# A change to a kernel

A Trainium2 kernel in raw Bass. Each change is traced through the code before it is run; then its result is given, and at the end why.

## The inputs

From the reference program:

~~~python
D_MODEL = 1024
BATCH = 1
SEQ = 1024
DEPTH = 1
DEC_BATCH = 8
DEC_SEQ = 1
PAST_LEN = 8192
PAGE_SIZE = 128
D_MIX = D_MODEL
D_HGRN = D_MIX // 2
D_S5 = D_MIX - D_HGRN
HGRN_HEAD_DIM = 128
HGRN_HEADS = D_HGRN // HGRN_HEAD_DIM
HGRN_CHUNK = 64
S5_GROUP_CH = 16
S5_GROUPS = D_S5 // S5_GROUP_CH
S5_STATE = 64
D_FF = ((8 * D_MODEL // 3 + 127) // 128) * 128
CONV_W = 3
D_IN_PROJ = 4 * D_HGRN + D_S5
ALPHA = (2 * DEPTH) ** 0.25
BETA = (8 * DEPTH) ** -0.25
LN_EPS = 1e-5
RMS_EPS = 1e-6
F_FLOOR = 1e-20
kernel_name = "hymba_hgrn2_s5_convffn_deepnorm_step"
~~~

The reference program's inputs, by name, type and shape:

~~~text
x_prompt: float32 [1, 1024, 1024]
x_sample: float32 [8, 1, 1024]
state_hgrn: float32 [1, 8, 4, 128, 128]
state_s5_re: float32 [1, 8, 32, 64]
state_s5_im: float32 [1, 8, 32, 64]
cache_ffn_conv: float32 [1, 8, 2, 5632]
w_in: float32 [1, 1024, 2560]
hgrn_lb_logits: float32 [1, 512]
hgrn_norm_g: float32 [1, 128]
s5_lambda_re: float32 [1, 32, 64]
s5_lambda_im: float32 [1, 32, 64]
s5_log_dt: float32 [1, 32]
s5_b_re: float32 [1, 32, 64, 16]
s5_b_im: float32 [1, 32, 64, 16]
s5_c_re: float32 [1, 32, 16, 64]
s5_c_im: float32 [1, 32, 16, 64]
s5_d: float32 [1, 512]
w_glu: float32 [1, 512, 512]
w_out: float32 [1, 1024, 1024]
ln1_g: float32 [1, 1024]
ln1_b: float32 [1, 1024]
w_ffn_up: float32 [1, 1024, 5632]
ffn_conv_w: float32 [1, 3, 5632]
ffn_conv_b: float32 [1, 5632]
w_ffn_down: float32 [1, 2816, 1024]
ln2_g: float32 [1, 1024]
ln2_b: float32 [1, 1024]
~~~

## The kernel

This version passes the check below. Parts that the changes do not touch are left out, as marked.

~~~python
import concourse.bass as bass
from concourse import mybir
from contextlib import ExitStack
F32 = mybir.dt.float32
F32R = mybir.dt.float32r
ALU = mybir.AluOpType
ACT = mybir.ActivationFunctionType
P = 128
D = 1024
KD = D // P
TP = 1024
NS = 8
T = TP + NS
NB = 3
CW = T // NB
# ... lines 16 to 18 left out
FF = 2816
JT = FF // P
G = 32
GC = G // HEADS
PR = GC // 2
SS = 64
L = 8
NL = TP // L
# ... lines 27 to 32 left out
PARTS = [(0, 4), (4, 4), (8, 4), (12, 5), (17, 5)]
NK = max(n for _, n in PARTS)
# ... lines 35 to 40 left out
U_N, F_N, GLU_N, OUT_N, FFN_N = 0, 4, 16, 20, 22
# ... lines 42 to 44 left out
HELD = 2 * NB
LAST_BANKS = [3 * m + b for m, b in LAST[:HELD]]
# ... lines 47 to 52 left out
DIRECT = (14, 15)
# ... lines 54 to 79 left out
def order():
    o, queue = [], []
    def unit(n, parts=None):
        last = len(rows_of(n)) - 1
# ... lines 84 to 94 left out
    def before(*step):
        while queue and step not in o:
# ... lines 97 to 107 left out
        elif step in ("a+", "b+"):
# ... lines 109 to 113 left out
        elif step in ("kt", "kv", "o"):
            o.append((step, h - 1))
        elif step in ("f0", "f1", "f2"):
# ... lines 117 to 152 left out
        elif step in ("zh", "zl"):
# ... lines 154 to 219 left out
def bank_uses():
# ... lines 221 to 234 left out
        elif s[0] in parts:
            names += [s + (x,) for x in parts[s[0]]]
    return {name: (i % 2, i // 2) for i, name in enumerate(names)}
USES = bank_uses()
AHEAD_BANK = USES[("ms", HEADS - 1, 1)][0]
def out_bank(i):
    return i % 6 if i else 6 + AHEAD_BANK
# ... lines 242 to 253 stand in the diff
        out += [("up", j0), ("down", q)] + [("up", j) for j in range(j0 + 1, j0 + nk)]
    return out + [("last", len(PARTS) - 1)]
STAGES = stages()
# ... lines 257 to 266 stand in the diff
def piece_count(j, name):
    return len(PIECES) * (j - PLAIN) + PIECES.index(name) + 1
def mix_count(j, name):
    return len(MIXES) * (j - PLAIN) + MIXES.index(name) + 1
def part_of(j):
    return max(q for q, (j0, _) in enumerate(PARTS) if j0 <= j)
def load_numbers():
    out, n = {}, FFN_N
    for kind, j in STAGES:
# ... lines 276 to 284 left out
    kind, j, x = w
# ... lines 286 to 290 left out
def slot_users():
    before, user = {}, {}
# ... lines 293 to 303 left out
        self.eng, self.own, self.count, self.last = eng, own, {}, None
# ... lines 305 to 313 left out
        self.last = (sem, self.count[key])
# ... lines 315 to 319 left out
def layer(nc, xT, w_units, w_v, w_glu, w_out, w_up, w_dn, s5q, s5p, dskip, lbl, normg, lnp, convp, s0, cache_old,
          yT, hp, s5st, cache_new, hs, cache_row0):
    ctx = ExitStack()
    with ctx:
        def sb(name, shape, dt=F32, c=ctx):
            return c.enter_context(nc.sbuf_tensor(name, shape, dt))
        def sem(name):
            return ctx.enter_context(nc.semaphore(name))
        XH, XL = sb("XH", [P, KD, T], F32R), sb("XL", [P, KD, T], F32R)
        raw = [sb(f"raw{i}", [P, KD * P]) for i in range(2)]
        wh = [sb(f"wh{i}", [P, KD * P], F32R) for i in range(2)]
        p0 = ExitStack()
        WS = [sb(f"WS{i}", [P, KD * P], F32, p0) for i in range(2)]
        p0.close()
        wl = [sb(f"wl{i}", [P, KD * P], F32R) for i in range(2)]
# ... lines 335 to 340 left out
        psum = ctx.enter_context(nc.psum_tensor("psum", [P, 8, 512], F32))
# ... lines 342 to 353 left out
        E = sb("E", [P, 2, PR, NL], F32, pa)
# ... lines 355 to 376 left out
        FZ, Q, SG, K, QP, DP, SC = ([even[x], odd[x]] for x in ("FZ", "Q", "SG", "K", "QP", "DP", "SC"))
# ... lines 378 to 390 left out
        TR = sb("TR", [P, KD, T], F32R, p2)
        p2.close()
        R = sb("R", [P, KD, T])
# ... lines 394 to 400 left out
        AH, AL = sb("AH", [P, NK, T], F32R), sb("AL", [P, NK, T], F32R)
# ... lines 402 to 408 left out
        hb = [sb(f"hb{i}", [P, T]) for i in range(2)]
        sqacc = sb("sqacc", [P, NB - 1, CW])
        cp = [sb(f"cp{i}", [P, 20]) for i in range(2)]
        uscr = nc.dram_tensor("uscr", [HEADS, P, T], F32).ap()
        fscr = nc.dram_tensor("fscr", [3 * HEADS, P, T], F32).ap()
# ... lines 414 to 417 left out
        def sems(names):
            return (sem(x) for x in names.split())
# ... lines 420 to 422 left out
        hi_done, lo_done = sems("hi_done lo_done")
# ... lines 424 to 426 left out
        act_own, dve_own, pool_own = sems("act_own dve_own pool_own")
        small_in, consts, dconsts, lbd, lbe = sems("small_in consts dconsts lbd lbe")
        row_in = [sem(f"row_in{i}") for i in range(KD)]
        w0_in, w0_hi, w0_lo = sems("w0_in w0_hi w0_lo")
        x_hi, x_lo = sems("x_hi x_lo")
        wv_hi, wv_lo, x_used = sems("wv_hi wv_lo x_used")
        st_out = [sem(f"st_out{i}") for i in range(3)]
        prm_in, (lam_in, u_in, t_in) = two("prm_in"), sems("lam_in u_in t_in")
        p_dt, p_e, p_ang, p_sin, wb_ready, ca_ready, k_ready = sems("p_dt p_e p_ang p_sin wb_ready ca_ready k_ready")
        h5_ready, ys_out, s5_full, s5_out = sems("h5_ready ys_out s5_full s5_out")
        fq_in, (sg_in, s0_in, hp_saved, hs_saved) = two("fq_in"), sems("sg_in s0_in hp_saved hs_saved")
        sig_done, sg_done, kf_ready, qp_ready, lv_ready = sems("sig_done sg_done kf_ready qp_ready lv_ready")
        sf_ready, sq_ready, rms_e, o_full, o_out = sems("sf_ready sq_ready rms_e o_full o_out")
        vs_out, vb_in, sn_ready = sems("vs_out vb_in sn_ready")
        y_in = [sem(f"y_in{i}") for i in range(HEADS)]
        g_hi, g_lo = sems("g_hi g_lo")
        z_ready, z_hi, z_lo, m_hi, m_lo = sems("z_ready z_hi z_lo m_hi m_lo")
        oa_in = [sem(f"oa_in{i}") for i in range(HEADS - 1)]
        wo_in = [sem(f"wo_in{m}") for m in range(2, KD)]
        wo_hi, wo_lo, out_done, out_evac = sems("wo_hi wo_lo out_done out_evac")
        acc1, mean1, xc1, sq1, sq1_low, sq1_high = sems("acc1 mean1 xc1 sq1 sq1_low sq1_high")
        var1, rstd1, t1, x1_hi, x1_lo, y_out = sems("var1 rstd1 t1 x1_hi x1_lo y_out")
        last_done, last_evac = sems("last_done last_evac")
        racc2, mean2, xc2, sq2, sq_used = sems("racc2 mean2 xc2 sq2 sq_used")
        var2, rstd2, t2, y_ready = sems("var2 rstd2 t2 y_ready")
# ... lines 452 to 458 stand in the diff
        t_sum, t_hi, t_lo = sems("t_sum t_hi t_lo")
        block = ctx.enter_context(nc.Block())
        def banks(slot):
            return psum[:, 3 * slot:3 * slot + 3, 0:CW]
# ... lines 463 to 485 left out
        def half(buf, slot):
            return buf[slot // 2][:, HW * (slot % 2):HW * (slot % 2) + HW]
        def raw_half(x):
            i = int(x[2]) - 1
            return raw[int(x[1]) - 1][:, HW * i:HW * i + HW]
        def in_raw(n):
            return loaded[n % 2], 16 * (n // 2 + 1)
        def used(w):
            kind, j, x = w
            if kind == "combo":
                return group_done, group_count(j, [g for g, c in GROUPS if c == x][-1])
            if kind == "tile":
                return tile_done, 2 * (j - 1) + x + 1
            return down_done, KD * j + x + 1
        def full(j, s):
# ... lines 501 to 506 stand in the diff
            return buf[:, k0:k0 + KH, blk(b)]
        T_SRC = {"T1": (0, 0), "T2": (KH, 1), "T4": (KH, 0), "T3": (0, 1)}
        def t_sums(x):
# ... lines 510 to 512 left out
        def t_high(x):
            return {"T1": rows(TR, 0, 2), "T2": rows(TR, KH, 2), "T3": rows(XH, 0, 1), "T4": rows(XL, 0, 1)}[x]
# ... lines 515 to 523 left out
        def _(sp):
            def load_weights(n, slot, src, width):
                if not isinstance(n, int) or n >= 2:
                    sp.wait_ge(lo_done, n - 1)
                sp.dma_start(raw[slot][:, 0:width], src).then_inc(loaded[slot], 16)
# ... lines 529 to 532 left out
            def store_unit(n):
                sp.wait_ge(*evacuated(n))
                dst = uscr[n] if n < F_N else fscr[n - F_N]
                sp.dma_start(dst, st[n % 3][:, 0:T]).then_inc(st_out[n % 3], 16)
# ... lines 537 to 556 left out
            for src, dst in ((lbl, lbt[:, 0, :]), (normg, ng[:, :]), (lnp, ln_sb[:, :, :]), (dskip, dk[:, :])):
                sp.dma_start(dst, src).then_inc(small_in, 16)
# ... lines 559 to 569 left out
            for step in ORDER:
                kind, c = step[0], step[1]
                if kind == "unit":
                    if c < DIRECT[0]:
                        store_unit(c)
                    if c + 3 < FFN_N:
                        src, width = static_source(c + 3)
# ... lines 577 to 594 left out
                elif kind == "hp_load":
# ... lines 596 to 599 left out
                    for i, dst in enumerate((FZ, Q)):
                        n = unit_of(i, c)
                        if n not in DIRECT:
                            sp.wait_ge(*stored(n % 3, n + 1))
                            sp.dma_start(dst[c % 2][:, :], fscr[n - F_N]).then_inc(fq_in[c % 2], 16)
# ... lines 605 to 654 left out
                        sp.dma_start(R[:, m, :], xT[m]).then_inc(row_in[m], 16)
            def raw_used(kind, j, x):
# ... lines 657 to 668 stand in the diff
                n = LOAD[w]
                raw_used(*by_load[n - 2])
                if kind == "up":
                    src, width = w_up[2 * j + x], KD * P
                else:
                    j0, nk = PARTS[j]
                    src, width = w_dn[x, :, j0 * P:(j0 + nk) * P], nk * P
                sp.dma_start(raw[n % 2][:, 0:width], src).then_inc(loaded[n % 2], 16)
# ... lines 677 to 680 left out
            def store_cache(j):
                for s in range(2):
                    sp.wait_ge(*full(j, s))
                    sp.dma_start(cache_new[2 * j + s], ub[s][:, TP:2 + T]).then_inc(cache_out[s], 16)
# ... lines 685 to 699 left out
            for s in range(2):
                weights_in(("up", 1, s))
            for b0, b1 in ((0, 2), (2, NB)):
                sp.wait_ge(x1_hi, KD * b1)
                for m in range(KD):
# ... lines 705 to 719 stand in the diff
                        weights_in(("down", nxt[1], 2))
                        weights_in(("down", nxt[1], 3))
                elif kind == "down":
                    for m in range(KD):
                        if m < KD // 2:
                            weights_in(("down", j, m + 4))
                        elif m < KD // 2 + 2:
                            weights_in(("up", nxt[1], m - KD // 2))
                        residual_out(j, m)
                        if m + 2 < KD:
                            residual_in(j, m + 2)
                else:
                    for i in range(2):
                        sp.wait_ge(rs_out[i], 16 * (KD // 2) * j)
                    sp.wait_ge(group_done, group_count(JT - 1, "P7"))
                    for m in range(KD):
                        sp.dma_start(R[:, m, :], rscr[m]).then_inc(row_in[m], 16)
                    for m in range(2, KD):
                        weights_in(("last", j, m))
                        if m == 3:
                            store_cache(JT - 1)
# ... lines 741 to 749 left out
            for s in range(2):
                sp.wait_ge(cache_out[s], 16 * JT)
        @block.scalar
        def _(act):
# ... lines 754 to 783 left out
            for step in ORDER:
                kind, c = step[0], step[1]
                if kind == "unit":
# ... lines 787 to 790 left out
                    if c < GLU_N:
                        if c in DIRECT:
# ... lines 793 to 796 left out
                            dst = (Q, SG)[c - DIRECT[0]][1][:, :]
                        else:
# ... lines 799 to 802 left out
                            dst = st[c % 3][:, 0:T]
# ... lines 804 to 921 left out
            def hi(w):
                kind, j, x = w
                for u in BEFORE[w]:
                    if u == ("tile", 0, 0) or u == ("tile", 0, 1):
                        act.wait_ge(mm_done, FFN_N + u[2] + 1)
                    else:
                        act.wait_ge(*used(u))
                if kind == "combo" and x[0] == "A":
                    act.wait_ge(*in_raw(LOAD["up", j, int(x[1]) - 1]))
                    dst, src = half(wh, COMBOS.index(x)), raw_half(x)
                elif kind == "combo":
                    act.wait_ge(w_sum, SUM_COUNT[w])
                    i = COMBOS.index(x)
                    dst, src = half(wh, i), half(WS, i)
                elif kind == "tile":
                    act.wait_ge(*in_raw(LOAD["up", j, x]))
                    dst, src = wh[2 * j + x][:, :], raw[x][:, :]
                else:
                    act.wait_ge(*in_raw(LOAD[w]))
                    n = PARTS[j][1] * P
                    dst, src = wh[x % 4][:, 0:n], raw[x % 2][:, 0:n]
                act.activation(dst, src, ACT.Copy).then_inc(w_hi, 1)
# ... lines 944 to 971 left out
            def evacuate_tile(j, s):
                if j:
                    act.wait_ge(tile_done, 2 * (j - 1) + s + 1)
                    act.wait_ge(conv_done, 2 * (j - 1) + s + 1)
                    act.wait_ge(cache_out[s], 16 * j)
                    act.wait_ge(a_lo, j)
# ... lines 978 to 983 left out
                act.activation(b3(hb[s][:, :]), banks(s), ACT.Identity, scale=cp[s][:, 2:3], bias=cp[s][:, 3:4]).then_inc(h_full[s], 1)
            def take(j, name, group, s, b, bank):
                act.wait_ge(group_done, group_count(j, group))
                act.wait_ge(conv_done, 2 * (j - 1) + s + 1)
                act.activation(ubb(s, b), psum[:, bank, 0:CW], ACT.Copy).then_inc(piece, 1)
# ... lines 989 to 996 stand in the diff
                act.activation(hb[1][:, :], hb[1][:, :], ACT.Silu).then_inc(silu_done, 1)
            def gated_hi(j):
                q = part_of(j)
# ... lines 1000 to 1002 left out
                act.activation(AH[:, j - PARTS[q][0], :], hb[0][:, :], ACT.Copy).then_inc(a_hi, 1)
            def high(x):
                act.wait_ge(t_sum, 4)
                act.wait_ge(r_saved[1], 16 * KD)
                if x in ("T3", "T4"):
                    act.wait_ge(tile_done, 2 * (PLAIN - 1))
                act.activation(t_high(x), t_sums(x), ACT.Copy).then_inc(t_hi, 1)
# ... lines 1010 to 1013 left out
            for (kind, j), before, nxt in zip(STAGES[1:], STAGES, STAGES[2:] + [None]):
                todo = weights_of(nxt) if nxt else []
                if kind == "up" and j < PLAIN:
                    silu(j - 1)
                    gated_hi(j - 1)
                    for w in todo[:2]:
                        hi(w)
                    evacuate_tile(j, 0)
                    for w in todo[2:6]:
                        hi(w)
                    evacuate_tile(j, 1)
                    for w in todo[6:]:
# ... lines 1026 to 1067 stand in the diff
                        hi(("down", j, m))
                    for w in todo:
                        hi(w)
                else:
                    silu(JT - 1)
                    gated_hi(JT - 1)
                    act.wait_ge(group_done, group_count(JT - 1, "F1"))
                    for m in range(2, KD):
                        act.wait_ge(*in_raw(LOAD["last", j, m]))
                        n = PARTS[j][1] * P
                        act.activation(XH[:, m, 0:n], raw[m % 2][:, 0:n], ACT.Copy).then_inc(w_hi, 1)
            exp_and_ln()
            for s in range(2):
                act.wait_ge(cache_out[s], 16 * JT)
            act.wait_ge(a_lo, JT)
# ... lines 1083 to 1098 left out
        def _(pool):
# ... lines 1100 to 1142 left out
            for b in range(NB):
                acc = hb[1][:, blk(b)]
                for m in range(1, KD - 1):
# ... lines 1146 to 1151 left out
                    summed = me(pool.tensor_tensor(acc, R[:, 0, blk(b)] if m == 1 else acc, R[:, m, blk(b)], ALU.add),
                                acc1 if m == KD - 2 else None)
                    if b and m == 2:
                        for k in range(1, 5):
                            add_squares_x1(b - 1, k)
            for k in range(1, 5):
# ... lines 1158 to 1211 stand in the diff
                pool.tensor_tensor(a, square(KD * b) if m == 1 else a, square(KD * b + m), ALU.add).then_inc(sq_used, 1)
                pool.wait_ge(sq_used, (KD - 1) * b + m)
            for b in range(NB):
                acc = hb[1][:, blk(b)]
# ... lines 1216 to 1228 left out
        def _(pe):
# ... lines 1230 to 1259 left out
            for step in ORDER:
# ... lines 1261 to 1304 left out
                elif kind == "s5_k":
                    pe.wait_ge(ca_ready, c + 1)
                    u = [Use((kind, c, q)) for q in range(2)]
                    for r in range(PR):
                        for i in range(2):
                            for q in range(2):
                                lo = SS * q
# ... lines 1312 to 1337 left out
                elif kind == "s5_y":
                    pe.wait_ge(h5_ready, c + 1)
                    pe.wait_ge(t_in, 16 * L * (c + 1))
                    for q in (step[2],):
                        u = [Use((kind, c, q + e)) for e in range(2)]
                        for n, pair in enumerate(zip(Y_GROUPS[q], Y_GROUPS[q + 1])):
# ... lines 1344 to 1346 left out
                            for i in range(2):
                                for e, g in enumerate(pair):
                                    r, lo = g // 2, SS * e
# ... lines 1350 to 1425 left out
            def mean_x1(b):
# ... lines 1427 to 1431 left out
                nc.tensor.matmul(psum[:, 6, 0:CW], ones_ln[:, :], R[:, KD - 1, blk(b)], start=False, stop=True).then_inc(mean1, 1)
            def variance_x1(b):
# ... lines 1434 to 1438 left out
                nc.tensor.matmul(psum[:, 7, 0:CW], ones_ln[:, :], sqacc[:, 1, :], start=False, stop=True).then_inc(var1, 1)
            for bank in range(2):
                pe.wait_ge(free[bank], sum(1 for b, k in USES.values() if b == bank))
# ... lines 1442 to 1471 left out
            def three(bank, w, k, xh, xl, start, stop, go_on=False):
                w_h, w_l = w
                for p_, (a, x) in enumerate(((w_h, xh), (w_h, xl), (w_l, xh))):
                    ins = nc.tensor.matmul(psum[:, bank, 0:CW], a[:, k * P:(k + 1) * P], x, start=(start and p_ == 0), stop=(stop and p_ == 2),
                                           skip_group_check=go_on)
# ... lines 1477 to 1483 stand in the diff
                        for b in range(NB):
                            last = three(3 * s + b, w, k, XH[:, k, blk(b)], XL[:, k, blk(b)], k == 0, k == KD - 1)
                    last.then_inc(tile_done, 1)
            def sources(name, k):
                if name in ("P4", "P5", "P6", "P7"):
                    x = {"P4": "T4", "P5": "T1", "P6": "T2", "P7": "T3"}[name]
                    return t_high(x)[:, k, :], t_low(x)[:, k, :]
                k0, b = {"P1": (0, 0), "P2": (KH, 0), "P3": (KH, 1), "E0": (0, 2), "E1": (KH, 2), "F0": (0, 2), "F1": (KH, 2)}[name]
                return XH[:, k0 + k, blk(b)], XL[:, k0 + k, blk(b)]
            def up_pair(j, before):
# ... lines 1494 to 1504 stand in the diff
                    elif name == "E0":
                        if before[0] == "down":
                            pe.wait_ge(down_evac, KD * (before[1] + 1))
                        elif e:
                            pe.wait_ge(piece, piece_count(j - 1, "E"))
                        else:
                            for s in range(2):
                                pe.wait_ge(h_full[s], PLAIN)
                    elif name == "P6":
# ... lines 1514 to 1546 stand in the diff
                    for k in range(nk):
                        for b in range(NB):
                            last = three(3 * (m % 2) + b, (wh[m % 4], wl[m % 4]), k, AH[:, k, blk(b)], AL[:, k, blk(b)], k == 0, k == nk - 1)
                    last.then_inc(down_done, 1)
            for (kind, j), before in zip(STAGES[1:], STAGES):
                if kind == "up" and j < PLAIN:
                    plain_pair(j)
                elif kind == "up":
# ... lines 1555 to 1558 left out
            def group(i, ks):
                m, b = LAST[i]
                bank = LAST_BANKS[i % HELD]
# ... lines 1562 to 1569 left out
            def mean(b):
# ... lines 1571 to 1573 left out
                nc.tensor.matmul(psum[:, 6, 0:CW], ones_ln[:, :], hb[1][:, blk(b)], start=True, stop=False)
                pe.wait_ge(*evacuated_last(KD - 1, b))
                nc.tensor.matmul(psum[:, 6, 0:CW], ones_ln[:, :], R[:, KD - 1, blk(b)], start=False, stop=True).then_inc(mean2, 1)
            def variance(b):
                pe.wait_ge(sq_used, (KD - 1) * (b + 1))
                if b:
                    pe.wait_ge(rstd2, b)
                nc.tensor.matmul(psum[:, 7, 0:CW], ones_ln[:, :], sqacc[:, b, :], start=True, stop=True).then_inc(var2, 1)
# ... lines 1582 to 1592 stand in the diff
            for i in range(HELD):
                group(i, [nk - 1])
# ... lines 1595 to 1601 stand in the diff
                    mean(b - 1)
                if b and m == 7:
                    variance(b - 1)
            mean(NB - 1)
            pe.wait_ge(rstd2, NB - 1)
            for m in range(KD):
                pe.wait_ge(sq2, KD * (NB - 1) + m + 1)
                last = nc.tensor.matmul(psum[:, 7, 0:CW], ones_ln[:, :], square(KD * (NB - 1) + m), start=(m == 0), stop=(m == KD - 1))
# ... lines 1610 to 1613 left out
        def _(dve):
# ... lines 1615 to 1629 left out
            def powers(A, top):
                m, n = 1, A.shape[2]
                while m < top:
                    w = min(m, top - m)
                    src = A[:, :, :, 1:1 + w]
# ... lines 1635 to 1885 left out
            def lo(n):
                dve.wait_ge(hi_done, n + 1)
                if n == LO_BEGIN:
                    dve.wait_ge(lo_done, LO_BEGIN)
                w = static_source(n)[1] if n < FFN_N else KD * P
                me(TT(wl[n % 2][:, 0:w], raw[n % 2][:, 0:w], wh[n % 2][:, 0:w].bitcast(F32), ALU.subtract), lo_done)
# ... lines 1892 to 1976 left out
            def scale_x1(b):
                def low(m):
                    dve.wait_ge(x1_hi, KD * b + m + 1)
                    me(TT(XL[:, m, blk(b)], R[:, m, blk(b)], XH[:, m, blk(b)].bitcast(F32), ALU.subtract), x1_lo)
# ... lines 1981 to 2010 left out
            def combine(dst, a, b_, op):
                dve.tensor_tensor(dst, a, b_, op).then_inc(t_sum, 1)
            def low(x, count):
                dve.wait_ge(t_hi, count)
                dve.tensor_tensor(t_low(x), t_sums(x), t_high(x).bitcast(F32), ALU.subtract).then_inc(t_lo, 1)
            def combine_rows():
                b11, b12, b21, b22 = rows(R, 0, 0), rows(R, 0, 1), rows(R, KH, 0), rows(R, KH, 1)
                dve.wait_ge(r_saved[0], 16 * KD)
                combine(b11, b12, b11, ALU.subtract)
                combine(b12, b22, b12, ALU.subtract)
# ... lines 2021 to 2027 stand in the diff
                    if u == ("tile", 0, 0) or u == ("tile", 0, 1):
                        dve.wait_ge(mm_done, FFN_N + u[2] + 1)
# ... lines 2030 to 2049 stand in the diff
                dve.wait_ge(cp_in[s], 16 * (j + 1))
                h_, u_, w = hb[s], ub[s], cp[s]
                STT(h_[:, 0:TP], u_[:, 1:1 + TP], w[:, 1:2], h_[:, 0:TP], ALU.mult, ALU.add)
                STT(h_[:, TP:T], w[:, 12:20], w[:, 1:2], h_[:, TP:T], ALU.mult, ALU.add).then_inc(h0_ready, 1)
                dve.wait_ge(h0_ready, 2 * j + s + 1)
                STT(h_[:, 0:TP], u_[:, 0:TP], w[:, 0:1], h_[:, 0:TP], ALU.mult, ALU.add)
                STT(h_[:, TP:T], w[:, 4:12], w[:, 0:1], h_[:, TP:T], ALU.mult, ALU.add).then_inc(conv_done, 1)
            def gate(j):
                dve.wait_ge(silu_done, j + 1)
                TT(hb[0][:, :], hb[0][:, :], hb[1][:, :], ALU.mult).then_inc(a_ready, 1)
            def c11(j):
# ... lines 2061 to 2109 stand in the diff
                    for m in range(KD):
                        dve.wait_ge(down_done, KD * j + m + 1)
                        dve.wait_ge(rs_in[m % 2], 16 * (KD // 2 * j + m // 2 + 1))
                        r = b3(RS[m % 2][:, :])
                        if j == 0:
# ... lines 2115 to 2126 stand in the diff
                    dve.wait_ge(*evacuated_last(m, b))
                    me(TT(R[:, m, blk(b)], R[:, m, blk(b)], psum[:, 6, 0:CW], ALU.subtract), xc2)
            def scale(b):
                dve.wait_ge(rstd2, b + 1)
                for m in range(KD):
                    dve.wait_ge(xc2, KD * b + m + 1)
                    me(TT(R[:, m, blk(b)], R[:, m, blk(b)], hb[0][:, blk(b)], ALU.mult), t2)
# ... lines 2134 to 2145 left out
def _layout(x_prompt, x_sample, state_hgrn, state_s5_re, state_s5_im, cache_ffn_conv, w_in, hgrn_lb_logits, hgrn_norm_g,
# ... lines 2147 to 2154 left out
    up = [t + JT * s for t in range(JT) for s in range(2)]
# ... lines 2156 to 2175 left out
def kernel(**inputs):
# ... lines 2177 to 2188 left out
    down = [2 * t + s for s in range(2) for t in range(JT)]
# ... lines 2190 to 2195 left out
~~~

## The check

Each version is built for the chip and then run in the instruction-level simulator with its race detector on. The run must end, and the outputs must be finite and agree with the reference within bounds. A version can fail by a data race, a semaphore race, a deadlock, NaN or inf, wrong values, a read of memory that it has not written, or a refusal by the build. The simulator fills memory that was never written with NaN and refuses most reads of bytes that still belong to an earlier tile.

## Change 1, to the kernel above

~~~diff
--- before.py
+++ after.py
@@ -242,12 +242,13 @@
 KH = KD // 2
 HW = KH * P
 PLAIN = 2
-COMBOS = ("A11", "A12", "S2", "S1", "S4", "A21", "S3", "A22")
-SUMS = ("S1", "S2", "S4", "S3")
-GROUPS = [("P1", "A11"), ("E0", "A11"), ("E1", "A12"), ("P6", "S2"), ("P2", "A12"), ("P4", "A22"),
-          ("P5", "S1"), ("P3", "S4"), ("F0", "A21"), ("P7", "S3"), ("F1", "A22")]
-PIECES = ("P1", "E", "U2", "U4", "C22", "F")
-MIXES = ("C11", "W", "C12", "D", "C21")
+COMBOS = ("A11", "A12", "S2", "S3", "S1", "A21", "S4", "A22")
+PREPARED = ("A11", "A12", "S3", "S1", "A21", "S2", "S4", "A22")
+SUMS = ("S3", "S2", "S1", "S4")
+GROUPS = [("P1", "A11"), ("E0", "A11"), ("E1", "A12"), ("P6", "S2"), ("P2", "A12"), ("P7", "S3"),
+          ("P5", "S1"), ("F0", "A21"), ("P3", "S4"), ("F1", "A22"), ("P4", "A22")]
+PIECES = ("P1", "E", "U2", "U4", "C12", "F")
+MIXES = ("C11", "C22", "C21")
 def stages():
     out = [("up", j) for j in range(PARTS[0][1])]
     for q, (j0, nk) in enumerate(PARTS[1:]):
@@ -257,10 +258,11 @@
 def weights_of(stage):
     kind, j = stage
     if kind == "up":
-        return [("tile", j, s) for s in range(2)] if j < PLAIN else [("combo", j, x) for x in COMBOS]
+        return [("tile", j, s) for s in range(2)] if j < PLAIN else [("combo", j, x) for x in PREPARED]
     return [(kind, j, m) for m in range(KD)]
 JOBS = [w for st in STAGES[1:] for w in weights_of(st)]
-W_COUNT = {w: i + 1 for i, w in enumerate(JOBS)}
+HI_COUNT = {w: i + 1 for i, w in enumerate(JOBS)}
+LO_COUNT = {w: i + 1 for kinds in (("combo",), ("tile", "down", "last")) for i, w in enumerate(w for w in JOBS if w[0] in kinds)}
 SUM_COUNT = {("combo", j, x): len(SUMS) * (j - PLAIN) + i + 1 for j in range(PLAIN, JT) for i, x in enumerate(SUMS)}
 def group_count(j, name):
     return len(GROUPS) * (j - PLAIN) + [g for g, _ in GROUPS].index(name) + 1
@@ -452,7 +454,7 @@
         cp_in, cache_out = two("cp_in"), two("cache_out")
         halo, u_full, h0_ready, conv_done, silu_done = sems("halo u_full h0_ready conv_done silu_done")
         a_ready, a_hi, a_lo, row0_out = sems("a_ready a_hi a_lo row0_out")
-        w_hi, w_lo, w_sum = sems("w_hi w_lo w_sum")
+        w_hi, c_lo, w_lo, w_sum = sems("w_hi c_lo w_lo w_sum")
         tile_done, group_done, down_done, piece, mix = sems("tile_done group_done down_done piece mix")
         h_full, rs_in, rs_out = two("h_full"), two("rs_in"), two("rs_out")
         down_evac, r_saved = sem("down_evac"), two("r_saved")
@@ -501,6 +503,8 @@
             if j < PLAIN:
                 return u_full, 2 * j + s + 1
             return piece, piece_count(j, "EF"[s])
+        def low_done(w):
+            return (c_lo if w[0] == "combo" else w_lo), LO_COUNT[w]
         def ubb(s, b):
             return ub[s][:, 2 + CW * b:2 + CW * b + CW]
         def rows(buf, k0, b):
@@ -657,12 +661,12 @@
                 if kind == "up" and j == 0:
                     sp.wait_ge(lo_done, FFN_N + x + 1)
                 elif kind == "up" and j < PLAIN:
-                    sp.wait_ge(w_lo, W_COUNT["tile", j, x])
+                    sp.wait_ge(*low_done(("tile", j, x)))
                 elif kind == "up":
-                    sp.wait_ge(w_lo, W_COUNT["combo", j, ("A12", "A22")[x]])
-                    sp.wait_ge(w_sum, SUM_COUNT["combo", j, "S3"])
+                    sp.wait_ge(*low_done(("combo", j, ("A12", "A22")[x])))
+                    sp.wait_ge(w_sum, SUM_COUNT["combo", j, ("S4", "S1")[x]])
                 else:
-                    sp.wait_ge(w_lo, W_COUNT[kind, j, x])
+                    sp.wait_ge(*low_done((kind, j, x)))
             by_load = {n: w for w, n in LOAD.items()}
             def weights_in(w):
                 kind, j, x = w
@@ -705,15 +709,11 @@
                     sp.dma_start(rscr[m][:, CW * b0:CW * b1], R[:, m, CW * b0:CW * b1]).then_inc(r_saved[b0 // 2], 16)
             for (kind, j), nxt in zip(STAGES[1:], STAGES[2:] + [None]):
                 if kind == "up":
+                    weights_in((nxt[0], nxt[1], 0))
                     conv_params(j, 0)
-                    if nxt[0] == "up":
-                        weights_in(("up", nxt[1], 0))
-                        weights_in(("up", nxt[1], 1))
-                    else:
-                        weights_in((nxt[0], nxt[1], 0))
-                        weights_in((nxt[0], nxt[1], 1))
+                    store_cache(j - 1)
+                    weights_in((nxt[0], nxt[1], 1))
                     conv_params(j, 1)
-                    store_cache(j - 1)
                     if nxt[0] == "down":
                         residual_in(nxt[1], 0)
                         residual_in(nxt[1], 1)
@@ -989,8 +989,8 @@
             def tap(j, s):
                 act.wait_ge(cp_in[s], 16 * (j + 1))
                 act.wait_ge(a_lo, j)
-                act.wait_ge(piece, piece_count(j, ("U4", "F")[s]))
-                act.wait_ge(mix, mix_count(j, ("C12", "C21")[s]))
+                act.wait_ge(piece, piece_count(j, ("C12", "F")[s]))
+                act.wait_ge(mix, mix_count(j, ("C11", "C21")[s]))
                 act.activation(hb[s][:, :], ub[s][:, 2:2 + T], ACT.Identity, scale=cp[s][:, 2:3], bias=cp[s][:, 3:4]).then_inc(h_full[s], 1)
             def silu(j):
                 act.wait_ge(conv_done, 2 * j + 2)
@@ -1026,42 +1026,40 @@
                         hi(w)
                 elif kind == "up":
                     bank = 6 + (j - PLAIN) % 2
-                    prev = before if before[0] == "up" else None
                     take(j, "P1", "P1", 0, 0, bank)
-                    if j == PLAIN:
-                        high("T4")
-                    act.wait_ge(cache_out[0], 16 * j)
-                    take(j, "E", "E1", 0, 2, 3)
-                    if prev:
-                        silu(j - 1)
                     if j == PLAIN:
                         high("T3")
                     if nxt[0] == "up":
                         hi(todo[0])
+                    act.wait_ge(cache_out[0], 16 * j)
+                    take(j, "E", "E1", 0, 2, 4)
+                    if before[0] == "up":
+                        silu(j - 1)
                     take(j, "U2", "P6", 1, 0, bank)
                     gated_hi(j - 1)
+                    if j == PLAIN:
+                        high("T4")
                     hi(todo[1] if nxt[0] == "up" else todo[0])
-                    take(j, "U4", "P5", 0, 1, bank)
                     if nxt[0] == "up":
                         hi(todo[2])
-                        hi(todo[3])
+                    take(j, "U4", "P5", 1, 1, bank)
+                    if nxt[0] == "up":
+                        for w in todo[3:6]:
+                            hi(w)
                     else:
                         hi(todo[1])
+                    take(j, "C12", "P3", 0, 1, bank)
                     tap(j, 0)
-                    if nxt[0] == "up":
-                        hi(todo[4])
-                        hi(todo[5])
-                    take(j, "C22", "P7", 1, 1, bank)
                     if nxt[0] == "down":
                         hi(todo[2])
                     act.wait_ge(cache_out[1], 16 * j)
-                    take(j, "F", "F1", 1, 2, 4)
-                    tap(j, 1)
+                    take(j, "F", "F1", 1, 2, 5)
                     if nxt[0] == "up":
                         hi(todo[6])
                         hi(todo[7])
                     elif nxt[0] == "down":
                         hi(todo[3])
+                    tap(j, 1)
                 elif kind == "down":
                     silu(before[1])
                     for m in range(4, KD):
@@ -1158,54 +1156,17 @@
                 add_squares_x1(NB - 1, k)
             def lo(w):
                 kind, j, x = w
-                pool.wait_ge(w_hi, W_COUNT[w])
-                if kind == "combo" and x[0] == "A":
-                    i = COMBOS.index(x)
-                    dst, src, high = half(wl, i), raw_half(x), half(wh, i)
-                elif kind == "combo":
-                    i = COMBOS.index(x)
-                    if x in ("S1", "S2"):
-                        pool.wait_ge(w_sum, SUM_COUNT["combo", j, {"S1": "S2", "S2": "S4"}[x]])
-                    dst, src, high = half(wl, i), half(WS, i), half(wh, i)
-                elif kind == "tile":
+                pool.wait_ge(w_hi, HI_COUNT[w])
+                if kind == "tile":
                     dst, src, high = wl[2 * j + x][:, :], raw[x][:, :], wh[2 * j + x][:, :]
                 else:
                     n = PARTS[j][1] * P
                     dst, high = (XL[:, x, 0:n], XH[:, x, 0:n]) if kind == "last" and x >= 2 else (wl[x % 4][:, 0:n], wh[x % 4][:, 0:n])
                     src = raw[x % 2][:, 0:n]
                 pool.tensor_tensor(dst, src, high.bitcast(F32), ALU.subtract).then_inc(w_lo, 1)
-            def gated_lo(j):
-                pool.wait_ge(a_hi, j + 1)
-                k = j - PARTS[part_of(j)][0]
-                pool.tensor_tensor(AL[:, k, :], hb[0][:, :], AH[:, k, :].bitcast(F32), ALU.subtract).then_inc(a_lo, 1)
-            for s in range(2):
-                lo(("tile", 1, s))
-            for (kind, j), nxt in zip(STAGES[1:], STAGES[2:] + [None]):
-                todo = weights_of(nxt) if nxt else []
-                if kind == "up":
-                    if j < PLAIN:
-                        gated_lo(j - 1)
-                        for w in todo:
-                            lo(w)
-                    else:
-                        if nxt[0] == "up":
-                            lo(todo[0])
-                            gated_lo(j - 1)
-                            for w in todo[1:]:
-                                lo(w)
-                        else:
-                            gated_lo(j - 1)
-                            for w in todo[:4 if nxt[0] == "down" else 2]:
-                                lo(w)
-                elif kind == "down":
-                    for m in range(4, KD):
-                        lo(("down", j, m))
-                    for w in todo:
-                        lo(w)
-                else:
-                    gated_lo(JT - 1)
-                    for m in range(2, KD):
-                        lo(("last", j, m))
+            for w in JOBS:
+                if w[0] != "combo":
+                    lo(w)
             def add_squares(b, m):
                 pool.wait_ge(sq2, KD * b + m + 1)
                 a = sqacc[:, b, :]
@@ -1477,7 +1438,7 @@
                 return ins
             def plain_pair(j):
                 for s in range(2):
-                    pe.wait_ge(w_lo, W_COUNT["tile", j, s])
+                    pe.wait_ge(*low_done(("tile", j, s)))
                     pe.wait_ge(h_full[s], j)
                     w = wh[2 * j + s], wl[2 * j + s]
                     for k in range(KD):
@@ -1494,11 +1455,10 @@
                 e = j - PLAIN
                 acc = 6 + e % 2
                 for name, combo in GROUPS:
-                    pe.wait_ge(w_lo, W_COUNT["combo", j, combo])
+                    pe.wait_ge(*low_done(("combo", j, combo)))
                     if name == "P1":
                         if e >= 2:
-                            pe.wait_ge(piece, piece_count(j - 2, "C22"))
-                            pe.wait_ge(mix, mix_count(j - 2, "C21"))
+                            pe.wait_ge(piece, piece_count(j - 2, "C12"))
                         else:
                             pe.wait_ge(xc1, KD * NB)
                             pe.wait_ge(rstd1, NB)
@@ -1514,33 +1474,34 @@
                         pe.wait_ge(piece, piece_count(j, "P1"))
                     elif name == "P2" and e:
                         pe.wait_ge(mix, mix_count(j - 1, "C11"))
-                    elif name == "P4" and e:
-                        pe.wait_ge(mix, mix_count(j - 1, "D"))
+                    elif name == "P7" and e:
+                        pe.wait_ge(mix, mix_count(j - 1, "C21"))
                     elif name == "P5":
                         pe.wait_ge(piece, piece_count(j, "U2"))
-                    elif name == "P3" and e:
-                        pe.wait_ge(mix, mix_count(j - 1, "C12"))
                     elif name == "F0" and e:
                         pe.wait_ge(piece, piece_count(j - 1, "F"))
-                    elif name == "P7":
+                    elif name == "P3":
                         pe.wait_ge(piece, piece_count(j, "U4"))
+                    elif name == "P4":
+                        pe.wait_ge(mix, mix_count(j, "C22"))
                     if e == 0 and name in ("P4", "P5", "P6", "P7"):
-                        pe.wait_ge(t_lo, {"P5": 1, "P6": 2, "P4": 3, "P7": 4}[name])
-                    bank = {"P1": acc, "P6": acc, "P5": acc, "P7": acc, "P2": 0, "P3": 1, "P4": 2, "E0": 3, "E1": 3, "F0": 4, "F1": 4}[name]
+                        pe.wait_ge(t_lo, {"P5": 1, "P6": 2, "P7": 3, "P4": 4}[name])
+                    bank = {"P1": acc, "P6": acc, "P5": acc, "P3": acc, "P2": 0, "P7": 3, "P4": 3, "E0": 4, "E1": 4, "F0": 5, "F1": 5}[name]
                     i = COMBOS.index(combo)
                     w = half(wh, i), half(wl, i)
-                    new, end = name not in ("P6", "P5", "P7", "E1", "F1"), name not in ("E0", "F0")
+                    new, end = name not in ("P6", "P5", "P3", "P4", "E1", "F1"), name not in ("E0", "F0")
                     for k in range(KH):
-                        last = three(bank, w, k, *sources(name, k), new and k == 0, end and k == KH - 1, name in ("P6", "P5", "P7"))
+                        last = three(bank, w, k, *sources(name, k), new and k == 0, end and k == KH - 1, name in ("P6", "P5", "P3", "P4"))
                     last.then_inc(group_done, 1)
             def down(q, before):
                 j0, nk = PARTS[q]
                 for m in range(KD):
-                    pe.wait_ge(w_lo, W_COUNT["down", q, m])
+                    pe.wait_ge(*low_done(("down", q, m)))
                     if m == 0:
                         pe.wait_ge(a_lo, j0 + nk)
-                        pe.wait_ge(mix, mix_count(before[1], "D"))
+                        pe.wait_ge(mix, mix_count(before[1], "C11"))
                     elif m == 1:
+                        pe.wait_ge(mix, mix_count(before[1], "C21"))
                         pe.wait_ge(piece, piece_count(before[1], "F"))
                     else:
                         pe.wait_ge(down_evac, KD * q + m - 1)
@@ -1582,11 +1543,12 @@
             for i in range(HELD):
                 m, b = LAST[i]
                 if b == 0:
-                    pe.wait_ge(w_lo, W_COUNT["last", q, m])
+                    pe.wait_ge(*low_done(("last", q, m)))
                 if i == 0:
                     pe.wait_ge(a_lo, j0 + nk - 1)
+                    pe.wait_ge(mix, mix_count(JT - 1, "C11"))
+                if i == NB:
                     pe.wait_ge(mix, mix_count(JT - 1, "C21"))
-                if i == NB:
                     pe.wait_ge(piece, piece_count(JT - 1, "F"))
                 group(i, range(nk - 1))
             pe.wait_ge(a_lo, JT)
@@ -1595,7 +1557,7 @@
             for i in range(HELD, len(LAST)):
                 m, b = LAST[i]
                 if b == 0:
-                    pe.wait_ge(w_lo, W_COUNT["last", q, m])
+                    pe.wait_ge(*low_done(("last", q, m)))
                 pe.wait_ge(last_evac, i - HELD + 1)
                 group(i, range(nk))
                 if b and m == 2:
@@ -2021,7 +1983,7 @@
                 dve.wait_ge(t_sum, 1)
                 combine(b22, b22, b11, ALU.subtract)
                 dve.wait_ge(t_sum, 3)
-                combine(b21, b22, b21, ALU.subtract)
+                combine(b21, b21, b22, ALU.subtract)
             def add_up(j, x):
                 slot = COMBOS.index(x)
                 for u in BEFORE["combo", j, x]:
@@ -2030,20 +1992,29 @@
                     else:
                         dve.wait_ge(*used(u))
                 dst = half(WS, slot)
-                s1, s2 = half(WS, COMBOS.index("S1")), half(WS, COMBOS.index("S2"))
-                if x == "S1":
+                s2, s3 = half(WS, COMBOS.index("S2")), half(WS, COMBOS.index("S3"))
+                if x == "S3":
                     for s in range(2):
                         dve.wait_ge(*in_raw(LOAD["up", j, s]))
+                    a, b_, op = raw_half("A11"), raw_half("A21"), ALU.subtract
+                elif x == "S2":
+                    dve.wait_ge(w_sum, SUM_COUNT["combo", j, "S3"])
+                    a, b_, op = raw_half("A22"), s3, ALU.subtract
+                elif x == "S1":
                     a, b_, op = raw_half("A21"), raw_half("A22"), ALU.add
-                elif x == "S2":
-                    dve.wait_ge(w_sum, SUM_COUNT["combo", j, "S1"])
-                    a, b_, op = s1, raw_half("A11"), ALU.subtract
-                elif x == "S4":
+                else:
                     dve.wait_ge(w_sum, SUM_COUNT["combo", j, "S2"])
                     a, b_, op = raw_half("A12"), s2, ALU.subtract
-                else:
-                    a, b_, op = raw_half("A11"), raw_half("A21"), ALU.subtract
                 TT(dst, a, b_, op).then_inc(w_sum, 1)
+            def low_up(j, x):
+                dve.wait_ge(w_hi, HI_COUNT["combo", j, x])
+                i = COMBOS.index(x)
+                src = raw_half(x) if x[0] == "A" else half(WS, i)
+                TT(half(wl, i), src, half(wh, i).bitcast(F32), ALU.subtract).then_inc(c_lo, 1)
+            def gated_lo(j):
+                dve.wait_ge(a_hi, j + 1)
+                k = j - PARTS[part_of(j)][0]
+                TT(AL[:, k, :], hb[0][:, :], AH[:, k, :].bitcast(F32), ALU.subtract).then_inc(a_lo, 1)
             def conv(j, s):
                 dve.wait_ge(h_full[s], j + 1)
                 dve.wait_ge(*full(j, s))
@@ -2061,49 +2032,64 @@
                 dve.wait_ge(group_done, group_count(j, "P2"))
                 dve.wait_ge(piece, piece_count(j, "P1"))
                 TT(ubb(0, 0), ubb(0, 0), psum[:, 0, 0:CW], ALU.add).then_inc(mix, 1)
-            def c12(j):
+            def c22(j):
+                dve.wait_ge(group_done, group_count(j, "P7"))
                 dve.wait_ge(piece, piece_count(j, "U4"))
-                TT(ubb(1, 0), ubb(1, 0), ubb(0, 1), ALU.subtract).then_inc(mix, 1)
-                dve.wait_ge(group_done, group_count(j, "P3"))
-                dve.wait_ge(mix, mix_count(j, "W"))
-                TT(ubb(0, 1), ubb(0, 1), psum[:, 1, 0:CW], ALU.add).then_inc(mix, 1)
+                TT(ubb(1, 1), ubb(1, 1), psum[:, 3, 0:CW], ALU.add).then_inc(mix, 1)
             def c21(j):
                 dve.wait_ge(group_done, group_count(j, "P4"))
-                TT(ubb(1, 0), ubb(1, 0), psum[:, 2, 0:CW], ALU.subtract).then_inc(mix, 1)
-                dve.wait_ge(piece, piece_count(j, "C22"))
-                dve.wait_ge(mix, mix_count(j, "D"))
-                TT(ubb(1, 0), ubb(1, 0), psum[:, 6 + (j - PLAIN) % 2, 0:CW], ALU.add).then_inc(mix, 1)
+                dve.wait_ge(piece, piece_count(j, "U2"))
+                TT(ubb(1, 0), ubb(1, 0), psum[:, 3, 0:CW], ALU.add).then_inc(mix, 1)
             combine_rows()
             conv(0, 0)
             low("T1", 1)
             low("T2", 2)
             for (kind, j), before, nxt in zip(STAGES[1:], STAGES, STAGES[2:] + [None]):
-                if kind == "up":
+                k = nxt[1] if nxt and nxt[0] == "up" else None
+                if kind == "up" and j < PLAIN:
+                    conv(j - 1, 1)
+                    gate(j - 1)
+                    gated_lo(j - 1)
+                    low_up(k, "A11")
+                    low_up(k, "A12")
+                    add_up(k, "S3")
+                    add_up(k, "S2")
+                    conv(j, 0)
+                    low_up(k, "S3")
+                    add_up(k, "S1")
+                    low_up(k, "S1")
+                    low_up(k, "A21")
+                    add_up(k, "S4")
+                    for x in PREPARED[5:]:
+                        low_up(k, x)
+                elif kind == "up":
                     if before[0] == "up":
                         conv(j - 1, 1)
-                        if j == PLAIN:
-                            low("T4", 3)
+                    if j == PLAIN:
+                        low("T3", 3)
+                    if k:
+                        low_up(k, "A11")
+                    if before[0] == "up":
                         gate(j - 1)
-                        if j == PLAIN:
-                            low("T3", 4)
-                    if j < PLAIN:
-                        for x in SUMS[:2]:
-                            add_up(nxt[1], x)
-                        conv(j, 0)
-                        for x in SUMS[2:]:
-                            add_up(nxt[1], x)
-                    else:
-                        c11(j)
-                        if nxt[0] == "up":
-                            add_up(nxt[1], "S1")
-                            add_up(nxt[1], "S2")
-                        c12(j)
-                        if nxt[0] == "up":
-                            add_up(nxt[1], "S4")
-                        conv(j, 0)
-                        c21(j)
-                        if nxt[0] == "up":
-                            add_up(nxt[1], "S3")
+                    c11(j)
+                    gated_lo(j - 1)
+                    if k:
+                        low_up(k, "A12")
+                        for x in SUMS[:3]:
+                            add_up(k, x)
+                    if j == PLAIN:
+                        low("T4", 4)
+                    c22(j)
+                    if k:
+                        for x in PREPARED[2:5]:
+                            low_up(k, x)
+                        add_up(k, "S4")
+                        low_up(k, "S2")
+                    conv(j, 0)
+                    c21(j)
+                    if k:
+                        low_up(k, "S4")
+                        low_up(k, "A22")
                 elif kind == "down":
                     conv(before[1], 1)
                     gate(before[1])
@@ -2115,12 +2101,23 @@
                             STT(r, r, ALPHA, banks(m % 2), ALU.mult, ALU.add).then_inc(down_evac, 1)
                         else:
                             TT(r, r, banks(m % 2), ALU.add).then_inc(down_evac, 1)
-                        if m >= 5:
-                            for x in (SUMS[:2], SUMS[2:3], SUMS[3:])[m - 5]:
-                                add_up(nxt[1], x)
+                        if m == 5:
+                            low_up(k, "A11")
+                            low_up(k, "A12")
+                            add_up(k, "S3")
+                            add_up(k, "S2")
+                        elif m == 6:
+                            add_up(k, "S1")
+                            for x in PREPARED[2:5]:
+                                low_up(k, x)
+                        elif m == 7:
+                            add_up(k, "S4")
+                            for x in PREPARED[5:]:
+                                low_up(k, x)
                 else:
                     conv(JT - 1, 1)
                     gate(JT - 1)
+                    gated_lo(JT - 1)
             def center(b):
                 dve.wait_ge(mean2, b + 1)
                 for m in range(KD):
~~~

### Trace

1. Hunks in order.
- Constants: `COMBOS` (slots of `wh`/`wl`/`WS`), `PREPARED`, `SUMS`, `GROUPS`, `PIECES`, `MIXES`.
- `weights_of` uses `PREPARED`; `W_COUNT` splits into `HI_COUNT` and `LO_COUNT`.
- New semaphore `c_lo`; helper `low_done`.
- SP: `raw_used` waits and the order of loads, `conv_params` and `store_cache`.
- ACT: `tap` waits, order of `take`/`hi`/`high`, E to bank 4, F to bank 5.
- Pool: combo lows and `gated_lo` removed; one loop over non-combo `JOBS`.
- PE: waits, banks (P2 0, P7/P4 3, E 4, F 5), P3 and P4 accumulating.
- `down` and last-stage waits.
- DVE: T4 sign, `add_up`, new `low_up`, `gated_lo`, `c22`, `c21`, new interleaving.

2. Algebra. Is each output block right? S3 = A11-A21; S2 = A22-S3 = A21+A22-A11; S1 = A21+A22; S4 = A12-S2. T1 = B12-B11, T3 = B22-B12, T2 = B22-T1, and `combine(b21, b21, b22, ...)` now gives B21-T2, the negated T4. acc holds P1, then +P6 (U2), +P5 (U4), +P3 (C12). Bank 3 holds P7, then P7+P4 with P4 negated. `c22` adds P7 to U4 in `ubb(1, 1)`; `c21` adds P7+P4 to U2 in `ubb(1, 0)`. `c11` is P1+P2. All four are the Winograd blocks.

3. PSUM flags. `new` is False for P6, P5, P3, P4, E1 and F1. P7 starts bank 3 and clears its bits; P4 adds where P7 set them. The Trainium skill's PSUM page says a synchronised read in the middle of a group is allowed, and P4 waits for `mix_count(j, "C22")`, so DVE's read of bank 3 is over. P6, P5 and P3 wait for the takes P1, U2 and U4. No conflict inside a pair.

4. Banks across pairs. P1 at e>=2 waits for piece C12 of j-2, the last reader of that acc now that DVE no longer reads it. P2 waits for C11 of j-1, P7 for C21, E0 for piece E, F0 for piece F. `down` m=0 writes banks 0-2 after C11; m=1 writes 3-5 after C21 and F (E comes earlier in `piece`). After a `down`, E0 waits for all `down_evac` before P2, P7 and F0. The order of `LAST` is left out; with m=0 first, its waits match banks 0-2 and 3-5.

5. Counts. ACT takes run P1, E, U2, U4, C12, F, equal to `PIECES`. DVE runs c11, c22, c21, equal to `MIXES`. `low_up` order in an ordinary pair: A11, A12; S3, S1, A21; S2; S4, A22: this is `PREPARED`. For j=1 and after a down it is the same. `add_up` is S3, S2, S1, S4 everywhere. ACT's `hi` takes todo[0] to todo[7] in order. Pool's loop keeps the order of tile, down and last, the order of their `LO_COUNT`; `w_lo` has Pool alone and `c_lo` DVE alone.

6. WS against wl. `p0.close()` stands before `wl`, so a `low_up` may overwrite its own sum. S3's sum is read by `add_up` S2, and S2's by S4. In a pair `SUMS[:3]` precedes `low_up` S3, and `add_up(k, "S4")` precedes `low_up(k, "S2")`. In `down`, S2 is summed at m=5 before low S3 at m=6, and S4 at m=7 before `PREPARED[5:]`. `low_up`'s reads of fresh sums are fenced by `w_hi`, behind ACT's wait on `w_sum`. The slots used in WS are still 2, 3, 4, 6.

7. raw reuse. raw[0] is freed by the low of A12 and sum S4 (which follows S3); raw[1] by the low of A22 and sum S1 (third, after S3 and S2). Every reader is covered.

8. Deadlock? Middle trip j=6, nxt up 7. `low_up(7, "A11")` needs hi(todo[0]), which ACT issues after take P1 and PE's E0. ACT's E needs `store_cache(5)`, behind loads whose lows were finished in stage 5. gate needs silu after E; c11 needs P2; `gated_lo` needs U2. hi S3 needs its sum, which follows low A12, and ACT has already issued hi A12. c22 needs U4, from P5 after U2. S4 needs P3 after U4. c21 needs P4 after c22; hi A22 needs P4; tap(6,1) needs C21, which DVE reaches after conv(6,0). No cycle. At j=2, T3 is 3 and T4 is 4 on both engines (`t_hi` on ACT, `t_lo` on DVE), and the table on PE agrees.

9. Who still reads the T operands when their storage is reclaimed? `TR` is taken in `p2`, `p2.close()` follows, and `R` of the same shape is allocated at once; ACT's `high` waits for `r_saved[1]` before writing `rows(TR, 0, 2)`, and `combine_rows` writes T sums into R. So T data sits in R's bytes. In the last stage SP runs, unchanged: `sp.wait_ge(group_done, group_count(JT - 1, "P7"))`, then `sp.dma_start(R[:, m, :], rscr[m])` for all m.

10. Numbers: old `GROUPS` had P7 tenth, and only F1 followed, which reads XH/XL. New P7 is sixth. With j=21 the wait is 11*19+6 = 215. P5 is count 216 and P4 is 220. P5 reads `t_high("T1")` = `rows(TR, 0, 2)`, k 0-3 in block 2 (columns 688 to 1031), exactly bytes that the DMAs for m=0..3 write. P5 itself waits for `piece` U2, so it runs after P6's evacuation and behind P7 on PE. The low of T4 may also lie there, but `t_low` is left out; P5 alone is enough.

11. Could another SP wait close it? In stage up 21 SP does `weights_in(("last", 4, 0))`, `conv_params(21, 0)`, `store_cache(20)`, `weights_in(("last", 4, 1))`, `conv_params(21, 1)`. The loads wait for lows and sums of pair 21, prepared in stage 20. `store_cache(20)` waits for piece E/F of pair 20. The body of `conv_params` is left out; it runs before the parameters of pair 21 arrive, and `tap(21, 0)` waits for `cp_in`. `rs_out` counts the down of part 3. No printed wait depends on P5 or P4 of pair 21. The DMA is therefore unordered with P5's reads on PE.

12. Other last-stage reuse: ACT writes `XH[:, m, 0:n]` and Pool `XL[:, x, 0:n]`, and P4 reads `rows(XL, 0, 1)` after F1. ACT has already run tap(21,1), which waits for C21 and so for P4. That one closes.

13. Weighing. Algebra, slots, counts, banks and progress hold on the printed lines. The one open access is the reload of R guarded by P7, which is no longer the last reader of T data. Values could suffer as well, but the race detector should meet the unordered DMA write against PE's P5 (and possibly P4) first. A data race is forecast.

Verdict before the run: it fails with a data race (chance of passing: 6 in 100).

### Result

The version failed with a data race.

~~~text
RaceCondition: Single-core race (core 0)
WRITE(R) without proper synchronization with prior op READ(TR) which is PE instruction #6878, but this WRITE is only synchronized with PE instructions through #6876. The current op is SDMA packets on HWDGE queue of SP (qSPDynamicHW) engines 0,1,2,3,4,5,6,7,8,9,10,11,12,13,14,15 (#466 on engine 0).
Prior Instruction I-11336 :  PE Matmult out=[dt.float32@psum_set+3584:[[4096, 128], [1, 344]]] in=[dt.float32r@TR_set:[[8256, 128], [1, 344]], dt.float32r@wh2_set:[[1024, 128], [1, 128]]] start_tensor_calc=False stop_tensor_calc=False tile_size=(128, 128) tile_position=(0, 0) 
Current Instruction I-910 :  SP DMACopy wait:S[group_done]>=215 out=[dt.float32@R_set:[[8256, 128], [1, 1032]]] in=[dt.float32@rscr_set:[[1032, 128], [1, 1032]]] queue=qSPDynamicHW mode=Copy oob_is_err=True cce_op=AluOpType.bypass single_packet=False ant_dge_precooked=True  update:S[row_in0]+=16
~~~

## Trying a fix

Steps 9 to 11 found this fault: the reload `I-910`, released at `group_done` 215 (new P7), overwrites R while P5's matmul `I-11336`, PE #6878, reads TR in the same bytes. The reload must wait for the last group, P4, at 220.

~~~diff
--- before.py
+++ after.py
@@ -732,5 +732,5 @@
                     for i in range(2):
                         sp.wait_ge(rs_out[i], 16 * (KD // 2) * j)
-                    sp.wait_ge(group_done, group_count(JT - 1, "P7"))
+                    sp.wait_ge(group_done, group_count(JT - 1, "P4"))
                     for m in range(KD):
                         sp.dma_start(R[:, m, :], rscr[m]).then_inc(row_in[m], 16)
~~~

P4 is eleventh in `GROUPS`, so count 220 covers every reader of T data, P5 included. P4 waits for C22, which needs P7 and U4; the loads, parameters and `store_cache(20)` they use are issued before this SP wait, so no cycle appears. ACT's write to XH stays behind C21 through `tap(21, 1)`. What remains is a hidden second fault in the reordered banks, slots or left-out lines. Passing is likelier than not. Chance of passing: 82 in 100.

The patched version passed the check.

The passing run confirms that the wait for 220 orders the reload behind the pair's readers and that no second fault shows; the patched version was not run on a chip. It cures the fault and undoes no part of the change. It gives up the overlap of the reload with F0 to P4; whether P4 itself reads those bytes rests on left-out lines.

## Why change 1 failed

The rule comes from the code: a reload must wait for the last group that reads the aliased bytes, here named by hand in SP's wait. Before the change P7 was tenth, at 11*19+10 = 219, and only F1 followed, which reads XH and XL; that position alone protected the reload. The Trainium skill's overview says that engines run independently and synchronise only through semaphores, so a chip has no order here either: P5 could multiply reloaded residual data. Whether it would lose that race there is not run.

The trace in hindsight. Steps 9 to 11 decided it, and they hold. The read that the message names starts at column 0 of TR, not at the 688 of step 10, so it is not the high-part read which step 10 cites. Output offset 3584 = 7*512 is bank 7, the acc of pair 21, and `start_tensor_calc=False` fits P5. The weights, `wh2` with no offset, fit slot 4 of `COMBOS`, S1, which only P5 uses. P5 multiplies the high weights by `t_high("T1")` and `t_low("T1")` alone, so the operand is `t_low("T1")`, whose own lines are left out; the high-part read belongs to the same group and was left unordered in the same way. Whether `t_low("T4")` also lies in TR rests on left-out lines, so P4's exposure stays open; the wait for 220 covers it anyway. Step 11 leaned on the unseen body of `conv_params`, and the result settles that nothing there orders the pair. Step 4's reading of `LAST` was conditional. The patched version, which differs by one line, supports the closing of algebra, banks, counts and progress in the simulator.

To carry over. When a change reorders a list whose positions set semaphore values, look up every wait that names an entry as "the last reader", also in unchanged lines and on other engines, and recount which later entries still read the bytes being reused.
